# A change to a kernel

A Trainium2 kernel in raw Bass. Each change is traced through the code before it is run; then its result is given, and at the end why.

## The inputs

From the reference program:

~~~python
D_MODEL = 1024
BATCH = 1
SEQ = 1024
DEPTH = 1
MEM_LEN = 256
ROPE_THETA = 10000.0
MAX_POS_OFFSET = 1024
RET_HEADS = 4
RET_DK = 64
RET_DV = 64
RET_CHUNK = 128
RET_W = RET_HEADS * RET_DV
SGU_GROUPS = 4
SGU_DIM = 64
SGU_CHUNK = 128
SGU_W = SGU_GROUPS * SGU_DIM
MLA_HEADS = 8
MLA_Q_RANK = 256
MLA_KV_RANK = 128
MLA_NOPE = 64
MLA_ROPE = 32
MLA_V = 64
MLA_W = MLA_HEADS * MLA_V
ATTN_BLOCK = 128
D_MIX = RET_W + SGU_W + MLA_W
IN_COLS = 4 * RET_W + 2 * SGU_W + MLA_Q_RANK + MLA_KV_RANK + MLA_ROPE
XA_HEADS = 4
XA_DIM = 128
XA_W = XA_HEADS * XA_DIM
N_EXPERTS = 16
N_GROUPS = 4
EXPERTS_PER_GROUP = N_EXPERTS // N_GROUPS
TOP_K = 2
D_EXPERT = 256
DEEPNORM_ALPHA = (2 * DEPTH) ** 0.25
DEEPNORM_BETA = (8 * DEPTH) ** -0.25
LN_EPS = 1e-5
kernel_name = 'hybrid_retention_sgu_mla_moe'
~~~

The reference program's inputs, by name, type and shape:

~~~text
x: float32 [1, 1024, 1024]
mem: float32 [1, 256, 1024]
positions: int32 [1, 1024]
w_in: float32 [1, 1024, 1952]
w_out: float32 [1, 1024, 1024]
sgu_ln_g: float32 [1, 256]
sgu_ln_b: float32 [1, 256]
sgu_w: float32 [1, 4, 128, 128]
sgu_b: float32 [1, 4, 128]
mla_q_norm_g: float32 [1, 256]
mla_w_uq: float32 [1, 256, 768]
mla_kv_norm_g: float32 [1, 128]
mla_w_ukv: float32 [1, 128, 1024]
xa_wq: float32 [1, 1024, 512]
xa_wk: float32 [1, 1024, 512]
xa_wv: float32 [1, 1024, 512]
xa_wo: float32 [1, 512, 1024]
ln_mix_g: float32 [1, 1024]
ln_mix_b: float32 [1, 1024]
ln_xa_g: float32 [1, 1024]
ln_xa_b: float32 [1, 1024]
ln_moe_g: float32 [1, 1024]
ln_moe_b: float32 [1, 1024]
router_w: float32 [1024, 16]
router_bias: float32 [16]
expert_w_gate: float32 [1, 16, 1024, 256]
expert_w_up: float32 [1, 16, 1024, 256]
expert_w_down: float32 [1, 16, 256, 1024]
~~~

## The kernel

This version passes the check below. Parts that the changes do not touch are left out, as marked.

~~~python
import math
import concourse.bass as bass
import numpy as np
from concourse import mybir
f32 = mybir.dt.float32
f32r = mybir.dt.float32r
i32 = mybir.dt.int32
bf16 = mybir.dt.bfloat16
ACT = mybir.ActivationFunctionType
ALU = mybir.AluOpType
AX = mybir.AxisListType
P = 128
S, D = 1024, 1024
NT = S // P
KD = D // P
# ... lines 16 to 20 left out
MH, NOPE, ROPE, MV = 8, 64, 32, 64
MQ = NOPE + ROPE
QR, KVR = 256, 128
MW = MH * MV
XH, XD = 4, 128
XW = XH * XD
NE, NG, EG, DE = 16, 4, 4, 256
CAP = 176
SLOTS = NE * CAP
NOWHERE = 65535
ROW = D + NE + 4
R_HIGH, R_LOW = D + NE, D + NE + 1
RUN = [g * EG + e for e in range(EG) for g in range(NG)]
EPS = 1e-5
ALPHA = 2.0 ** 0.25
MLA_SCALE = MQ ** -0.5
XA_SCALE = XD ** -0.5
NEG = -1.0e30
CH_QK, CH_VG, CH_UV, CH_LAT = range(4)
CHUNK_W = [2 * RW, 2 * RW, 2 * SW, QR + KVR + ROPE]
CHUNK_AT = [0, 2 * RW, 4 * RW, 4 * RW + 2 * SW]
IN_COLS = sum(CHUNK_W)
C_ID, C_MASK, C_DEC, C_QDEC, C_INNER, C_ST, C_FREQ, C_TRI = 0, 128, 256, 768, 1024, 1280, 1282, 1346
# ... lines 44 to 49 stand in the diff
    lg = np.log1p(-(2.0 ** (-5.0 - np.arange(RH))))
    c[:, C_ID:C_ID + P] = np.eye(P)
    c[:, C_MASK:C_MASK + P] = np.where(r[None, :] <= r[:, None], 0.0, NEG)
    for h in range(RH):
        diff = r[None, :] - r[:, None]
        dec = np.where(diff >= 0, np.exp(lg[h] * np.maximum(diff, 0)), 0.0) * RD ** -0.5
        c[:, C_DEC + P * h:C_DEC + P * (h + 1)] = dec
        c[:, C_INNER + RD * h:C_INNER + RD * (h + 1)] = (np.exp(lg[h] * (P - 1 - r)) * RD ** -0.5)[:, None]
        rows = slice(RD * (h % 2), RD * (h % 2) + RD)
        c[rows, C_QDEC + P * (h // 2):C_QDEC + P * (h // 2) + P] = np.exp(lg[h] * (r + 1))[None, :]
        c[rows, C_ST + h // 2] = np.exp(lg[h] * P)
    fr, fm = ((10000.0 ** (-np.arange(0, d, 2, dtype=np.float32) / np.float32(d)).astype(np.float64))
              .astype(np.float32) for d in (RD, ROPE))
    c[:, C_FREQ:C_FREQ + NF] = np.concatenate([fr, fm, fm])[None, :]
    c[:, C_TRI:C_TRI + P] = (r[:, None] <= r[None, :])
    return c.astype(np.float32)
class Shared:
    pass
def placer(nc):
    def at(name, kib, shape, dt=f32):
        return nc.alloc_sbuf_tensor_at(name, shape, dt, offset=SBUF_BASE + int(kib * 1024))
# ... lines 71 to 73 left out
def project(nc, k):
    at, A = k.at, k.dram
    RAWX, RAWW = 4, 8
    xhi = at("xhi", 73, [P, KD, S], f32r)
    xlo = at("xlo", 105, [P, KD, S], f32r)
    whi = at("whi", 137, [P, KD, 512], f32r)
    wlo = at("wlo", 153, [P, KD, 512], f32r)
    xraw = at("xraw", 169, [P, RAWX, S])
    wraw = at("wraw", 185, [P, RAWW, 512])
# ... lines 83 to 114 left out
    with nc.psum_tensor("unit_ps", [P, 4, 512], f32) as ps, \
            nc.Block() as block:
        units = [(c, t) for c in (CH_QK, CH_LAT, CH_UV, CH_VG) for t in range(NT)]
# ... lines 118 to 132 left out
        def _(sp):
            for c in range(4):
                for s in range(KD):
# ... lines 136 to 144 left out
                    sp.dma_start(wraw[:, s, 0:w], A["w_in"][s * P:(s + 1) * P, o:o + w]).then_inc(w_loaded[s], 16)
# ... lines 146 to 159 left out
        def _(act):
            def split_w(c, s):
# ... lines 162 to 165 left out
                act.activation(whi[:, s, 0:w], wraw[:, s, 0:w], ACT.Copy).then_inc(w_hi_done, 1)
            for s in range(KD):
                act.wait_ge(x_loaded[s % RAWX], 16 * (s // RAWX + 1))
                act.activation(xhi[:, s, :], xraw[:, s % RAWX, :], ACT.Copy).then_inc(x_hi_done, 1)
# ... lines 170 to 176 left out
            for u, (c, t) in enumerate(units):
# ... lines 178 to 180 left out
                if c == CH_VG:
                    act.activation(k.rv[:, t, :], ps[:, b, 0:RW], ACT.Copy).then_inc(act_part, 1)
# ... lines 183 to 185 left out
                elif c == CH_UV:
                    act.activation(k.su[:, t, :], ps[:, b, 0:SW], ACT.Copy).then_inc(act_part, 1)
# ... lines 188 to 194 left out
        def _(pe):
            def part(u, s):
                c, t = units[u]
# ... lines 198 to 204 left out
                pe.matmul(o, hi, whi[:, s, 0:w], start=(s == 0), stop=False)
                pe.matmul(o, hi, wlo[:, s, 0:w], start=False, stop=False)
                last = pe.matmul(o, lo, whi[:, s, 0:w], start=False, stop=(s == KD - 1))
# ... lines 208 to 214 left out
            for u in range(BANKS, len(units)):
# ... lines 216 to 219 left out
        def _(dve):
# ... lines 221 to 225 left out
            def split_w(c, s):
# ... lines 227 to 229 left out
                dve.tensor_tensor(wlo[:, s, 0:w], wraw[:, s, 0:w], whi[:, s, 0:w].bitcast(f32), ALU.subtract)\
                   .then_inc(w_lo_done, 1)
            def reduce_angles(s):
# ... lines 233 to 241 left out
                elif s == 3:
                    link(dve.tensor_scalar(turns[:], ang[:], 1.0 / (2 * math.pi), magic, ALU.mult, ALU.add))
                    link(dve.tensor_scalar(turns[:], turns[:], magic, None, ALU.subtract))
# ... lines 245 to 260 left out
            for s in range(KD):
                dve.wait_ge(x_hi_done, s + 1)
                dve.tensor_tensor(xlo[:, s, :], xraw[:, s % RAWX, :], xhi[:, s, :].bitcast(f32), ALU.subtract)\
# ... lines 264 to 268 left out
            for u, (c, t) in enumerate(units):
# ... lines 270 to 274 left out
                if c == CH_QK:
# ... lines 276 to 282 left out
                    dve.tensor_tensor(o4[:, :, 0, :], a4[:, :, 0, :], b4[:, :, 1, :], ALU.subtract)
                    link(dve.tensor_tensor(o4[:, :, 1, :], b4[:, :, 0, :], a4[:, :, 1, :], ALU.add))
                elif c == CH_LAT:
# ... lines 286 to 289 left out
                    dve.tensor_tensor(k.kr[:, t, 0:16], ta[:, 0:16], tb[:, 16:32], ALU.subtract)
# ... lines 291 to 295 left out
                elif c == CH_UV:
# ... lines 297 to 300 left out
                    dve.tensor_scalar(ta[:, 0:SW], ps[:, b, SW:2 * SW], mv[:, 0:1], rs[:, 0:1], ALU.subtract, ALU.mult)\
# ... lines 302 to 329 left out
def prepare(nc, k):
    at, A, cst = k.at, k.dram, k.cst
# ... lines 332 to 342 left out
    qtok = at("q_tok", 89, [P, 2, MH, MQ])
    ta = at("mla_rope_a", 95, [P, MH, ROPE])
    tb = at("mla_rope_b", 96, [P, MH, ROPE])
    kd = at("ret_kd", 97, [P, 2, RH, RD])
    on = at("ret_on", 99, [P, RH, RD])
    ident = cst[:, C_ID:C_ID + P]
    HD = 4 * MQ
# ... lines 350 to 376 left out
    with nc.psum_tensor("banks2", [P, 8, 512], f32) as ps, \
# ... lines 378 to 380 left out
        def _(pe):
# ... lines 382 to 396 left out
            for t in range(NT):
# ... lines 398 to 416 left out
                for h in (0, 2, 1, 3):
                    r = slice(RD * (h % 2), RD * (h % 2) + RD)
# ... lines 419 to 449 left out
                for h in range(MH):
                    last = pe.transpose(ps[0:MQ, 3 + h // 4, (h % 4) * P:(h % 4 + 1) * P], qtok[:, b, h, :], ident)
                last.then_inc(q_t, 1)
        @block.scalar
        def _(act):
            def copy_latents(t):
                act.wait_ge(lat_t, t + 1)
                act.activation(lat[:, t % 2, :], ps[:, 0, 0:QR + KVR], ACT.Copy).then_inc(lat_copied, 1)
                act.wait_ge(qk_t, t + 1)
                if t >= 2:
                    act.wait_ge(qd_made, t - 1)
                act.activation(qkt[:, t % 2, :], ps[:, 1, :], ACT.Copy).then_inc(qk_copied, 1)
            copy_latents(0)
            for t in range(NT):
                tok = slice(t * P, (t + 1) * P)
                act.wait_ge(v_sum, t + 1)
                act.activation(k.v[:, t, :], ps[:, 2, :], ACT.Copy).then_inc(v_copied, 1)
                act.wait_ge(q_sum, t + 1)
                act.activation(qtok[:, t % 2, :, 0:NOPE].rearrange("p (j h) d -> p j h d", j=2),
                               ps[:, 3:5, 0:HD].rearrange("p j (h d) -> p j h d", d=MQ)[:, :, :, 0:NOPE], ACT.Copy)\
                   .then_inc(qn_copied, 1)
                if t + 1 < NT:
                    copy_latents(t + 1)
                act.wait_ge(kn_sum, t + 1)
                for j in range(2):
                    act.activation(k.kT[0:NOPE, j:MH:2, tok],
                                   ps[NOPE * j:NOPE * (j + 1), 5, :].rearrange("p (h t) -> p h t", t=P), ACT.Copy)\
# ... lines 477 to 483 stand in the diff
        def _(dve):
            chain = [0]
            def link(ins):
                chain[0] += 1
                ins.then_inc(dve_chain, 1)
                dve.wait_ge(dve_chain, chain[0])
            dve.memset(state[:], 0.0).then_inc(state_zeroed, 1)
            for t in range(NT):
                b = t % 2
                tok = slice(t * P, (t + 1) * P)
                dve.wait_ge(lat_copied, t + 1)
                dve.tensor_copy(k.kT[NOPE:MQ, :, tok], over(ps[0:ROPE, 0:1, 3 * P:4 * P], [ROPE, MH, P]))\
                   .then_inc(kr_copied, 1)
                dve.wait_ge(qk_copied, t + 1)
                if t:
                    dve.wait_ge(out_sum, t)
                dve.tensor_tensor(qdt[:], qkt[:, b, 0:2 * P], cst[:, C_QDEC:C_QDEC + 2 * P], ALU.mult).then_inc(qd_made, 1)
                dve.wait_ge(sc_sum, t + 1)
                decay = cst[:, C_DEC:C_DEC + RH * P].rearrange("p (h n) -> p h n", n=P)
                for j in range(2):
# ... lines 504 to 507 left out
                x = ps[:, 3:5, 0:HD].rearrange("p j (h d) -> p j h d", d=MQ)[:, :, :, NOPE:MQ]
# ... lines 509 to 515 left out
                dve.tensor_tensor(qtok[:, b, :, NOPE:NOPE + 16], ta[:, :, 0:16], tb[:, :, 16:32], ALU.subtract)
                dve.tensor_tensor(qtok[:, b, :, NOPE + 16:MQ], tb[:, :, 0:16], ta[:, :, 16:32], ALU.add).then_inc(q_rotated, 1)
# ... lines 518 to 522 left out
                    last = dve.bn_aggr(mv4[:, h, :], st4[:, h, :])
                last.then_inc(var_ready, 1)
                for g in range(SG):
                    dve.scalar_tensor_tensor(k.mixA[:, t, RW + g * SD:RW + (g + 1) * SD], ps[:, 7, RW + g * SD:RW + (g + 1) * SD],
                                             sgb[:, g:g + 1], k.su[:, t, g * SD:(g + 1) * SD], ALU.add, ALU.mult)
                if t + 1 < NT:
                    dve.wait_ge(kv_sum, t + 1)
                    for h in range(RH):
                        r = slice(RD * (h % 2), RD * (h % 2) + RD)
                        blk = ps[r, 6, (h // 2) * P + RD * (h % 2):(h // 2) * P + RD * (h % 2) + RD]
                        st = state[r, h // 2, r]
                        last = dve.scalar_tensor_tensor(st, st, cst[r, C_ST + h // 2:C_ST + h // 2 + 1], blk, ALU.mult, ALU.add)
                    last.then_inc(state_made, 1)
                    dve.wait_ge(rstd_ready, t + 1)
                    for h in range(RH):
                        last = dve.tensor_scalar(on[:, h, :], ps[:, 7, h * RD:(h + 1) * RD], mv4[:, h, 0:1], rs4[:, h:h + 1],
                                                 ALU.subtract, ALU.mult)
                    last.then_inc(out_taken, 1)
                    dve.wait_ge(out_taken, t + 1)
                    link(dve.scalar_tensor_tensor(k.mixA[:, t, 0:RW], on[:].rearrange("p h d -> p (h d)"), 0.5, k.sg[:, t, :],
# ... lines 543 to 549 stand in the diff
            chain = [0]
            def link(ins):
                chain[0] += 1
                ins.then_inc(pool_chain, 1)
                pool.wait_ge(pool_chain, chain[0])
            link(pool.memset(half4[:], -0.5))
            for t in range(NT):
                if t >= 2:
                    pool.wait_ge(kv_sum, t - 1)
                if t + 1 < NT:
                    pool.tensor_tensor(kd[:, t % 2].rearrange("p h d -> p (h d)"), k.qk[:, t, RW:2 * RW],
                                       cst[:, C_INNER:C_INNER + RW], ALU.mult).then_inc(kd_made, 1)
                pool.wait_ge(var_ready, t + 1)
                link(pool.tensor_scalar(ve4[:, :, None], mv4[:, :, 1:2], EPS, None, ALU.add))
                if t:
                    pool.wait_ge(out_taken, t)
                pool.tensor_tensor(rs4[:], ve4[:], half4[:], ALU.pow).then_inc(rstd_ready, 1)
def attend(nc, k):
    at, A, cst = k.at, k.dram, k.cst
    prob = at("prob", 12, [P, 2, 2, 4 * P])
    probT = at("prob_T", 20, [P, 2, 2, 4 * P])
    nmx = at("neg_max", 28, [P, 2, 2])
# ... lines 572 to 577 stand in the diff
    scored = k.sem("scored")
    max_ready = k.sem("max_ready")
    exps = k.sem("exps")
    p_t = k.sem("p_t")
    pT_copied = k.sem("pT_copied")
    pT_copied_act = k.sem("pT_copied_act")
    pv_done = k.sem("pv_done")
# ... lines 585 to 590 stand in the diff
            nc.psum_tensor("t_ps", [P, 2, 512], f32) as tps, \
            nc.psum_tensor("o_ps", [P, 2, 512], f32) as ops, \
# ... lines 593 to 605 stand in the diff
        @block.tensor
        def _(pe):
            def scores(u):
# ... lines 609 to 617 stand in the diff
                for j, (h, a, z) in enumerate(parts(u)):
                    if u:
                        pe.wait_ge(pT_copied if j == 0 else pT_copied_act, u)
                    for m in range(z - a):
                        last = pe.transpose(tps[:, j, m * P:(m + 1) * P], prob[:, u % 2, j, m * P:(m + 1) * P], ident)
                    last.then_inc(p_t, 1)
            def values(u):
                i, h0 = units[u]
                pe.wait_ge(pT_copied, u + 1)
                pe.wait_ge(pT_copied_act, u + 1)
                if h0 == 0 and i >= 2:
                    pe.wait_ge(o_taken, i - 1)
                if u == units.index((1, 0)):
                    pe.wait_ge(ret_normed, 1)
                for j, (h, a, z) in enumerate(parts(u)):
                    for m in range(a, z):
                        last = pe.matmul(ops[:, i % 2, h * MV:(h + 1) * MV], probT[:, u % 2, j, (m - a) * P:(m - a + 1) * P],
                                         k.v[:, m, h * MV:(h + 1) * MV], start=(m == 0), stop=(m == i))
                last.then_inc(pv_done, 1)
            n = len(units)
            for u in range(n + 2):
                if u < n:
                    scores(u)
                if 0 <= u - 2:
                    values(u - 2)
                if 0 <= u - 1 < n:
# ... lines 644 to 650 stand in the diff
                    if u >= 2:
                        act.wait_ge(p_t, 2 * (u - 1))
                    if i < 4:
                        for j in range(2):
                            act.activation(prob[:, u % 2, j, 0:(i + 1) * P], sps[:, u % 2, j, 0:(i + 1) * P], ACT.Exp,
                                           bias=nmx[:, u % 2, j:j + 1], accum_out=rsum[:, i, h + j:h + j + 1]).then_inc(exps, 1)
                    else:
                        act.activation(prob[:, u % 2].rearrange("p j n -> p (j n)")[:, 0:(i + 1) * P],
                                       sps[:, u % 2].rearrange("p j n -> p (j n)")[:, 0:(i + 1) * P], ACT.Exp,
                                       bias=nmx[:, u % 2, 0:1], accum_out=rsum[:, i, h:h + 1]).then_inc(exps, 2)
                if u >= 1:
                    v = u - 1
                    _, a, z = parts(v)[1]
                    act.wait_ge(p_t, 2 * (v + 1))
                    if v >= 2:
                        act.wait_ge(pv_done, v - 1)
                    act.activation(probT[:, v % 2, 1, 0:(z - a) * P], tps[:, 1, 0:(z - a) * P], ACT.Copy).then_inc(pT_copied_act, 1)
        @block.vector
        def _(dve):
            chain = [0]
# ... lines 671 to 674 left out
            def take(i):
                dve.wait_ge(pv_done, units.index((i + 1, 0)) if i + 1 < NT else len(units))
                link(dve.reciprocal(rinv[:, i, :], rsum[:, i, :]))
                dve.tensor_tensor(k.mixB[:, i, :].rearrange("p (h d) -> p h d", d=MV),
                                  ops[:, i % 2, :].rearrange("p (h d) -> p h d", d=MV),
                                  over(rinv[:, i, :, None], [P, MH, MV]), ALU.mult).then_inc(o_taken, 1)
            def end_retention():
                dve.wait_ge(k.ret_rstd_ready, NT)
                for h in range(RH):
                    last = dve.tensor_scalar(on[:, h, :], ret_ps[:, 7, h * RD:(h + 1) * RD], mv4[:, h, 0:1], rs4[:, h:h + 1],
                                             ALU.subtract, ALU.mult)
                last.then_inc(ret_normed, 1)
                dve.wait_ge(ret_normed, 1)
                dve.scalar_tensor_tensor(k.mixA[:, NT - 1, 0:RW], on[:].rearrange("p h d -> p (h d)"), 0.5, k.sg[:, NT - 1, :],
                                         ALU.mult, ALU.mult).then_inc(ret_gated, 1)
            for u in range(len(units) + 1):
                if u == 2:
                    end_retention()
                if u < len(units):
                    i, h = units[u]
                    dve.wait_ge(scored, u + 1)
                    s = sps[:, u % 2].rearrange("p j n -> p (j n)")
                    d = sps[:, u % 2, :, i * P:(i + 1) * P] if i < 4 else s[:, None, i * P:(i + 1) * P]
                    link(dve.tensor_tensor(d, d, over(cst[:, None, C_MASK:C_MASK + P], [P, d.shape[1], P]), ALU.add))
                    if u >= 2:
                        dve.wait_ge(exps, 2 * (u - 1))
                    if i < 4:
                        dve.tensor_reduce(nmx[:, u % 2, :], sps[:, u % 2, :, 0:(i + 1) * P], AX.X, ALU.max, negate=True).then_inc(max_ready, 1)
                    else:
                        dve.tensor_reduce(nmx[:, u % 2, 0:1], s[:, 0:(i + 1) * P], AX.X, ALU.max, negate=True).then_inc(max_ready, 1)
                if u >= 1:
                    v = u - 1
                    _, a, z = parts(v)[0]
                    dve.wait_ge(p_t, 2 * v + 1)
                    if v >= 2:
                        dve.wait_ge(pv_done, v - 1)
                    dve.tensor_copy(probT[:, v % 2, 0, 0:(z - a) * P], tps[:, 0, 0:(z - a) * P]).then_inc(pT_copied, 1)
                    if units[v][0] and v == units.index((units[v][0], 0)) + 1:
                        take(units[v][0] - 1)
# ... lines 714 to 720 stand in the diff
    mlo = at("mixT_lo", 20, [P, 2, KD, P], f32r)
    wraw = k.w_out_raw
    whi = at("wo_hi", 105, [P, KD, D], f32r)
    wlo = at("wo_lo", 137, [P, KD, D], f32r)
    g = at("ln1_g", 62, [P, D])
    b = at("ln1_b", 66, [P, D])
    st = at("ln1_st", 201.625, [P, 2, 6])
    mv = at("ln1_mv", 201.6875, [P, 2, 2])
    rs = at("ln1_rs", 201.75, [P, 2])
    half = at("ln1_half", 201.875, [P, 1])
    ident = cst[:, C_ID:C_ID + P]
    x1 = k.x1
    tmp = at("ln1_tmp", 202, [P, D])
    memT = k.memT
    rawq = at("wq_raw", 89, [P, KD, XW])
    q_hi, mem_loaded, q_loaded = k.sem("wq_hi_done"), k.sem("mem_loaded"), k.sem("wq_loaded")
    keys_sum = k.sem("keys_sum")
    loaded = k.sem("x_gains_loaded")
    w_hi, w_lo = k.sem("wo_hi_done"), k.sem("wo_lo_done")
    mix_t, m_hi, m_lo = k.sem("mix_t"), k.sem("mix_hi"), k.sem("mix_lo")
    summed, taken = k.sem("mix_summed"), k.sem("mix_taken")
    var_ready, rstd_ready = k.sem("ln1_var"), k.sem("ln1_rstd")
    dve_chain, pool_chain = k.sem("chain4"), k.sem("pool_chain4")
    with nc.psum_tensor("mixT_ps", [P, 2, 2, 512], f32) as tps, \
            nc.psum_tensor("mix_acc", [P, 2, 2, 512], f32) as acc, \
            nc.Block() as block:
        @block.sync
# ... lines 748 to 756 stand in the diff
            sp.wait_ge(mix_t, 4)
            sp.dma_start(memT[:], A["memT"].rearrange("(s p) n -> p s n", p=P)).then_inc(mem_loaded, 16)
            sp.wait_ge(mix_t, NT)
            sp.dma_start(rawq[:], A["xa_wq"].rearrange("(s p) n -> p s n", p=P)).then_inc(q_loaded, 16)
        @block.tensor
        def _(pe):
            def turn(t):
                if t >= 2:
                    pe.wait_ge(m_lo, t - 1)
                for j in range(KD):
                    src = k.mixA if j < 4 else k.mixB
                    last = pe.transpose(tps[:, t % 2, j // 4, (j % 4) * P:(j % 4 + 1) * P],
                                        src[:, t, (j % 4) * P:(j % 4 + 1) * P], ident)
                last.then_inc(mix_t, 1)
            turn(0)
            for t in range(NT):
                if t + 1 < NT:
                    turn(t + 1)
                pe.wait_ge(m_lo, t + 1)
                if t >= 2:
                    pe.wait_ge(taken, t - 1)
                for s in range(KD):
                    if t == 0:
                        pe.wait_ge(w_lo, s + 1)
                    hi, lo = mhi[:, t % 2, s, :], mlo[:, t % 2, s, :]
                    for j in range(2):
                        o, c = acc[:, t % 2, j, :], slice(512 * j, 512 * j + 512)
                        pe.matmul(o, hi, whi[:, s, c], start=(s == 0), stop=False)
                        pe.matmul(o, hi, wlo[:, s, c], start=False, stop=False)
                        last = pe.matmul(o, lo, whi[:, s, c], start=False, stop=(s == KD - 1))
                last.then_inc(summed, 1)
            pe.wait_ge(mem_loaded, 16)
            pe.wait_ge(k.kv_loaded, 16 * 2 * KD)
            for u in range(XH):
                for s in range(KD):
                    last = pe.matmul(tps[:, u // 2, u % 2, 0:MEM], k.wk[:, s, u * XD:(u + 1) * XD], memT[:, s, :],
                                     start=(s == 0), stop=(s == KD - 1))
                last.then_inc(keys_sum, 1)
        @block.scalar
        def _(act):
            for t in range(NT):
# ... lines 798 to 804 stand in the diff
                act.activation(mhi[:, t % 2].rearrange("p s c -> p (s c)"), tps[:, t % 2].rearrange("p j c -> p (j c)"), ACT.Copy)\
                   .then_inc(m_hi, 1)
            act.wait_ge(q_loaded, 16)
            act.wait_ge(summed, NT)
            for s in range(KD):
                act.activation(k.wq_hi[:, s, :], rawq[:, s, :], ACT.Copy).then_inc(q_hi, 1)
        @block.vector
        def _(dve):
            chain = [0]
            def link(ins):
                chain[0] += 1
                ins.then_inc(dve_chain, 1)
                dve.wait_ge(dve_chain, chain[0])
            def rest(t):
                dve.wait_ge(m_hi, t + 1)
                dve.tensor_tensor(mlo[:, t % 2].rearrange("p s c -> p (s c)"), tps[:, t % 2].rearrange("p j c -> p (j c)"),
                                  mhi[:, t % 2].rearrange("p s c -> p (s c)").bitcast(f32), ALU.subtract).then_inc(m_lo, 1)
            def norm(t):
                dve.wait_ge(rstd_ready, t + 1)
                link(dve.scalar_tensor_tensor(tmp[:], x1[:, t, 0:D], mv[:, t % 2, 0:1], g[:], ALU.subtract, ALU.mult))
                link(dve.scalar_tensor_tensor(x1[:, t, 0:D], tmp[:], rs[:, t % 2:t % 2 + 1], b[:], ALU.mult, ALU.add))
# ... lines 826 to 832 stand in the diff
                    rest(t + 1)
                dve.wait_ge(summed, t + 1)
                dve.scalar_tensor_tensor(x1[:, t, 0:D], x1[:, t, 0:D], ALPHA, acc[:, t % 2].rearrange("p j c -> p (j c)"), ALU.mult, ALU.add)\
                   .then_inc(taken, 1)
                dve.wait_ge(taken, t + 1)
                for j in range(2):
                    last = dve.bn_stats(st[:, j, :], x1[:, t, 512 * j:512 * j + 512])
                link(last)
                dve.bn_aggr(mv[:, t % 2, :], st[:].rearrange("p j c -> p (j c)")).then_inc(var_ready, 1)
                if t:
                    norm(t - 1)
            norm(NT - 1)
            for s in range(KD):
                dve.wait_ge(q_hi, s + 1)
                dve.tensor_tensor(k.wq_lo[:, s, :], rawq[:, s, :], k.wq_hi[:, s, :].bitcast(f32), ALU.subtract)
            for u in range(XH):
                dve.wait_ge(keys_sum, u + 1)
                dve.tensor_copy(k.xkT[:, u, :], tps[:, u // 2, u % 2, 0:MEM])
        @block.gpsimd
        def _(pool):
# ... lines 853 to 862 left out
def cross_attend(nc, k):
    at, A, cst = k.at, k.dram, k.cst
# ... lines 865 to 869 left out
    qT = at("xqT", 87, [P, XH, P])
# ... lines 871 to 879 left out
    o_loaded, w_hi, w_lo = k.sem("xwo_loaded"), k.sem("xwo_hi_done"), k.sem("xwo_lo_done")
# ... lines 881 to 921 left out
    scored, maxed, exps, scaled = k.sem("xscored"), k.sem("xmaxed"), k.sem("xexps"), k.sem("xscaled")
# ... lines 923 to 930 left out
    with nc.psum_tensor("x_tps", [P, 2, 512], f32) as tps, nc.psum_tensor("x_qps", [P, 512], f32) as qps, \
            nc.psum_tensor("x_sps", [P, 2, 512], f32) as sps, nc.psum_tensor("x_ops", [P, 512], f32) as ops, \
            nc.psum_tensor("x_acc", [P, 2, 512], f32) as acc, nc.Block(no_gpsimd_drain=True) as block:
        place_ps = [sps[:, 0, 0:4 * NE], qps[:, 128:128 + 2 * NE], qps[:, 192:192 + 2 * NE]]
        first_ps = [sps[:, 0, 0:2 * CAP], sps[:, 1, 0:2 * CAP], ops[:, 0:2 * CAP], acc[:, 0, 0:2 * CAP]]
        @block.sync
        def _(sp):
# ... lines 938 to 943 left out
            sp.wait_ge(w_lo, XH)
# ... lines 945 to 951 left out
        def _(pe):
# ... lines 953 to 978 left out
            def scores(t):
# ... lines 980 to 982 left out
                for h in range(XH):
                    last = pe.matmul(sps[:, h // 2, (h % 2) * MEM:(h % 2 + 1) * MEM], qT[:, h, :], k.xkT[:, h, :], start=True, stop=True)
                last.then_inc(scored, 1)
# ... lines 986 to 1036 left out
            def outputs(t):
                pe.wait_ge(o_lo, t + 1)
                if t == 0:
                    pe.wait_ge(w_lo, XH)
# ... lines 1041 to 1043 left out
                for s in range(XH):
                    for j in range(2):
                        o, c = acc[:, j, :], slice(512 * j, 512 * j + 512)
# ... lines 1047 to 1112 left out
        def _(act):
            def x_high(t):
# ... lines 1115 to 1117 left out
                act.activation(xhi[:].rearrange(flat), tps[:].rearrange(flat), ACT.Copy).then_inc(x_hi, 1)
            def copy_x2(t):
# ... lines 1120 to 1122 left out
                act.activation(x2T[:].rearrange("p s c -> p (s c)"), tps[:].rearrange(flat), ACT.Copy).then_inc(x2_copied, 1)
# ... lines 1124 to 1127 left out
            for t in range(NT + 1):
                if t:
# ... lines 1130 to 1132 left out
                    act.activation(probT[:].rearrange(flat), tps[:].rearrange(flat), ACT.Copy).then_inc(pT_taken, 1)
                if t < NT:
                    act.wait_ge(q_sum, t + 1)
                    act.activation(qtok[:], qps[:], ACT.Copy, scale=XA_SCALE).then_inc(q_taken, 1)
                if t:
# ... lines 1138 to 1140 left out
                    act.activation(ohi[:].rearrange(flat), ops[:], ACT.Copy).then_inc(o_hi, 1)
                if t < NT:
                    act.wait_ge(q_t, t + 1)
                    act.activation(qT[:].rearrange(flat), qps[:], ACT.Copy).then_inc(qT_taken, 1)
                if t >= 3:
                    copy_x2(t - 3)
                if t < NT:
# ... lines 1148 to 1150 left out
                    for h in range(XH):
                        act.activation(prob[:, h, :], sps[:, h // 2, (h % 2) * MEM:(h % 2 + 1) * MEM], ACT.Exp,
# ... lines 1153 to 1157 left out
                if t == 0:
                    for s in range(XH):
                        act.wait_ge(o_loaded, 16 * XH)
                        act.activation(k.xwo_hi[:, s, :], rawo[:, s, :], ACT.Copy).then_inc(w_hi, 1)
# ... lines 1162 to 1164 left out
            for c in range(4):
                act.wait_ge(first_sum, c + 1)
                act.activation(k.xgT[:, 2 * c:2 * c + 2, :], first_ps[c].rearrange("p (s c) -> p s c", c=CAP), ACT.Copy).then_inc(k.xgT_made, 1)
        @block.vector
        def _(dve):
# ... lines 1170 to 1174 left out
            def x_rest(t):
                dve.wait_ge(x_hi, t + 1)
                dve.tensor_tensor(xlo[:].rearrange(flat), tps[:].rearrange(flat), xhi[:].rearrange(flat).bitcast(f32), ALU.subtract)\
# ... lines 1178 to 1186 left out
            def norm(t):
# ... lines 1188 to 1190 left out
                link(dve.scalar_tensor_tensor(tmp[:], x1[:, t, 0:D], mv[:, t % 2, 0:1], g[:], ALU.subtract, ALU.mult))
# ... lines 1192 to 1202 left out
            def rank_experts(n):
                lo, hi = BATCHES[n]
                t = slice(lo, hi)
# ... lines 1206 to 1216 left out
            def choose(n):
                lo, hi = BATCHES[n]
                t = slice(lo, hi)
# ... lines 1220 to 1230 left out
            def number(n):
                lo, hi = BATCHES[n]
                t = slice(lo, hi)
# ... lines 1234 to 1244 left out
                link(dve.tensor_tensor(code[:, t, 1], code[:, t, 1], code[:, t, 0], ALU.subtract))
# ... lines 1246 to 1254 left out
            for t in range(NT + 1):
                if t:
                    dve.wait_ge(o_hi, t)
                    dve.tensor_tensor(olo[:].rearrange(flat), ops[:], ohi[:].rearrange(flat).bitcast(f32), ALU.subtract)\
                       .then_inc(o_lo, 1)
                if t < NT:
                    dve.wait_ge(scored, t + 1)
                    for j in range(2):
                        last = dve.tensor_reduce(nmx[:, 2 * j:2 * j + 2], sps[:, j, :].rearrange("p (h m) -> p h m", m=MEM), AX.X, ALU.max, negate=True)
# ... lines 1264 to 1274 left out
                if t == 0:
# ... lines 1276 to 1278 left out
                    for s in range(XH):
                        dve.wait_ge(w_hi, s + 1)
                        dve.tensor_tensor(k.xwo_lo[:, s, :], rawo[:, s, :], k.xwo_hi[:, s, :].bitcast(f32), ALU.subtract).then_inc(w_lo, 1)
# ... lines 1282 to 1295 left out
            link(dve.tensor_tensor(over_cap[:], sel[:], fits[:], ALU.subtract))
# ... lines 1297 to 1338 left out
def experts(nc, k):
    at, A, cst = k.at, k.dram, k.cst
# ... lines 1341 to 1389 left out
    with nc.psum_tensor("rowsT_ps", [P, 3, 512], f32) as tps, nc.psum_tensor("h_ps", [P, 2, 512], f32) as hps, \
            nc.psum_tensor("y_ps", [P, 3, 512], f32) as yps, nc.Block(no_gpsimd_drain=True) as block:
        @block.sync
        def _(sp):
            k.any_over["sp"] = sp.value_load(k.over_flag[0:1, 0:1], min_val=0, max_val=2 * S)
# ... lines 1395 to 1419 left out
        def _(pool):
            k.any_over["pool"] = pool.value_load(k.over_flag[0:1, 0:1], min_val=0, max_val=2 * S)
# ... lines 1422 to 1445 left out
            def step(n, h, e, b, last):
# ... lines 1447 to 1457 left out
                for c in range(2):
                    hold(out_made, n(2, c + 3))
                    pool.indirect_dma_start(A["out"], bass.IndirectOffsetOnAxis(ap=ids[0:ROWS[c], b, c, 1:2], axis=0), o[c][:], None,
                                            bounds_check=S - 1, oob_is_err=False).then_inc(out_scattered, 16)
# ... lines 1462 to 1466 left out
        def _(pe):
# ... lines 1468 to 1477 left out
            def step(n, h, e, b, last):
                pe.wait_ge(x_done, n(1, 1))
                pe.wait_ge(gu_loaded[b], h(16, 16))
                for m in range(2):
                    pe.wait_ge(hmul, n(2, m + 1))
                    for gu in range(2):
                        w = slice(gu * DE + m * P, gu * DE + (m + 1) * P)
# ... lines 1485 to 1487 left out
                if last:
                    k.any_over["pe"] = pe.value_load(k.over_flag[0:1, 0:1], min_val=0, max_val=2 * S)
# ... lines 1490 to 1512 left out
        def _(act):
            k.any_over["act"] = act.value_load(k.over_flag[0:1, 0:1], min_val=0, max_val=2 * S)
            def rows_over():
                for j in range(2):
                    act.activation(xT[:, 4 * j:4 * j + 4, 0:P], tps[:, j, :].rearrange("p (s c) -> p s c", c=P), ACT.Copy)
                act.activation(xT[:, :, P:CAP], tps[:, 2, 0:KD * B1].rearrange("p (s c) -> p s c", c=B1), ACT.Copy).then_inc(x_done, 1)
            def split_down(b):
                for s in range(4):
                    act.activation(dn_hi[:, b, s, :], dn_raw[:, s, :], ACT.Copy).then_inc(dn_hi_done, 1)
# ... lines 1522 to 1525 left out
            def step(n, h, e, b, last):
                for m in range(2):
# ... lines 1528 to 1532 left out
                    act.activation(hhi[:, m, :], hh[:, m, :], ACT.Copy).then_inc(hhi_done, 1)
# ... lines 1534 to 1547 left out
        def _(dve):
            k.any_over["dve"] = dve.value_load(k.over_flag[0:1, 0:1], min_val=0, max_val=2 * S)
            def split_down(b, n):
                for s in range(4):
                    dve.wait_ge(dn_hi_done, n(4, s + 1))
                    dve.tensor_tensor(dn_lo[:, b, s, :], dn_raw[:, s, :], dn_hi[:, b, s, :].bitcast(f32), ALU.subtract).then_inc(dn_lo_done, 1)
# ... lines 1554 to 1556 left out
            def put_out(n):
                dve.wait_ge(rstd_made, n(1, 1))
                dve.wait_ge(out_free, n(1, 1))
                for c in range(2):
                    r = slice(0, ROWS[c])
# ... lines 1562 to 1575 left out
            def step(n, h, e, b, last):
                for m in range(2):
# ... lines 1578 to 1580 left out
                    dve.tensor_tensor(hlo[:, m, :], hh[:, m, :], hhi[:, m, :].bitcast(f32), ALU.subtract).then_inc(hlo_done, 1)
# ... lines 1582 to 1588 left out
                for u, (c, j) in enumerate(UNITS):
                    r, f = slice(0, ROWS[c]), slice(512 * j, 512 * j + 512)
# ... lines 1591 to 1593 left out
                for c in range(2):
                    r = slice(0, ROWS[c])
                    dve.wait_ge(z_made, n(4, 2 * c + 6))
                    dve.scalar_tensor_tensor(nmean[r, c:c + 1], zsum[r, c, 0:1], zsum[r, c, 1:2], share[r, :], ALU.add, ALU.mult).then_inc(mean_made, 1)
                for c in range(2):
                    r = slice(0, ROWS[c])
# ... lines 1600 to 1610 left out
def overflow(nc, k):
    at, A, cst = k.at, k.dram, k.cst
# ... lines 1613 to 1639 left out
    with nc.psum_tensor("ovT_ps", [P, 2, 512], f32) as tps, nc.psum_tensor("ov_h_ps", [P, 512], f32) as hps, \
            nc.psum_tensor("ov_y_ps", [P, 2, 512], f32) as yps, nc.Block(no_gpsimd_drain=True) as block:
# ... lines 1642 to 1696 left out
        def _(act):
            with act.If(k.any_over["act"] > 0):
                def tile(n, e, t):
# ... lines 1700 to 1704 left out
                    act.activation(ysb[:], yps[:].rearrange("p j c -> p (j c)"), ACT.Copy, scale=wgt[:]).then_inc(y_out, 1)
                over_all(act, lambda e: None, tile)
        @block.vector
        def _(dve):
            with dve.If(k.any_over["dve"] > 0):
# ... lines 1710 to 1729 left out
                for t in range(NT):
# ... lines 1731 to 1738 left out
                    dve.scalar_tensor_tensor(tmp[:], x, mv[:, 0:1], g[:], ALU.subtract, ALU.mult).then_inc(chain, 1)
                    dve.wait_ge(chain, 4 * t + 3)
                    dve.wait_ge(rstd_made, t + 1)
                    dve.scalar_tensor_tensor(x, tmp[:], rs[:], b_[:], ALU.mult, ALU.add).then_inc(out_made, 1)
                    dve.wait_ge(out_made, t + 1)
                    dve.sem_inc(chain, 1)
def program(nc, A, upto=99):
    k = Shared()
    k.dram = A
    k.at = at = placer(nc)
    k.sem = nc.alloc_semaphore
    k.cst = at("constants", 0, [P, C_COLS])
    k.sin = at("sin", 6, [P, NT, NF])
    k.cos = at("cos", 8, [P, NT, NF])
    k.qk = at("qk", 12, [P, NT, 2 * RW])
    k.rv = at("rv", 28, [P, NT, RW])
    k.sg = at("sg", 36, [P, NT, RW])
    k.su = at("su", 44, [P, NT, SW])
    k.sv = at("sv", 52, [P, NT, SW])
    k.cq = at("cq", 60, [P, NT, QR])
    k.ckv = at("ckv", 68, [P, NT, KVR])
    k.kr = at("kr", 72, [P, NT, ROPE])
# ... lines 1761 to 1769 stand in the diff
    k.gq, k.gkv, k.sgb = at("q_norm_g", 10, [P, 2]), at("kv_norm_g", 10.0625, [P, 1]), at("sgu_bias", 10.125, [P, SG])
    k.up_loaded, k.up_ready = k.sem("up_loaded"), k.sem("up_ready")
    k.x1 = at("x1", 169, [P, NT, ROW])
    k.wk, k.wv, k.kv_loaded = at("xa_wk_raw", 30, [P, KD, XW]), at("xa_wv_raw", 46, [P, KD, XW]), k.sem("kv_loaded")
    k.wq_hi, k.wq_lo = at("wq_hi", 105, [P, KD, XW], f32r), at("wq_lo", 121, [P, KD, XW], f32r)
    k.xwo_hi, k.xwo_lo = at("xwo_hi", 137, [P, XH, D], f32r), at("xwo_lo", 153, [P, XH, D], f32r)
    k.memT = at("memT", 73, [P, KD, MEM])
    k.xkT, k.xv = at("xkT", 12, [P, XH, MEM]), at("xv", 16, [P, 2, XW])
    k.xs_dram = nc.dram_tensor("slot_rows", [SLOTS, ROW], f32).ap()
    k.z_dram = nc.dram_tensor("slot_sums", [SLOTS, D], f32).ap()
    k.rows_scattered, k.rows_zeroed = k.sem("rows_scattered"), k.sem("rows_zeroed")
    k.slot = at("slots", 11, [P, NT, 2], i32)
    k.any_over = {}
    k.over_flag = at("over_flag", 11.0625, [1, 1], i32)
    k.comb_over = at("combine_over", 11.125, [P, NT, NE])
    k.xgT, k.xgT_made = at("xgT", 137, [P, KD, CAP]), k.sem("first_xgT_made")
    k.e_gu = at("e_gate_up", 105, [P, 2, KD, 512])
    k.e_dn = at("e_down_raw", 89, [P, 4, 512])
    k.gu_loaded, k.dn_loaded = [k.sem("gate_up_loaded_even"), k.sem("gate_up_loaded_odd")], k.sem("down_loaded")
    k.g3, k.b3 = at("ln3_g", 97, [P, D]), at("ln3_b", 101, [P, D])
# ... lines 1790 to 1793 left out
        def sem(name):
            used.append(nc.alloc_semaphore(name))
            return used[-1]
        k.sem, k.used = sem, used
        f(nc, k)
    return k
def layouts(x, mem, positions, w_in, w_out, sgu_ln_g, sgu_ln_b, sgu_w, sgu_b,
# ... lines 1801 to 1808 left out
    a["xT"] = c(np.transpose(x[0]).reshape(KD, P, S))
# ... lines 1810 to 1815 left out
    kv = mla_w_ukv[0].reshape(KVR, MH, 2, NOPE)
# ... lines 1817 to 1819 left out
    a["w_out"] = c(w_out[0])
# ... lines 1821 to 1828 left out
def kernel(**inputs):
# ... lines 1830 to 1834 left out
    aps["out"] = nc.dram_tensor("out", [S, D], f32, kind="ExternalOutput").ap()
    program(nc, aps)
    r = run_bass_kernel_spmd(nc, [arrays], core_ids=[0])
    return r.results[0]["out"].reshape(1, S, D)
~~~

## The check

Each version is built for the chip and then run in the instruction-level simulator with its race detector on. The run must end, and the outputs must be finite and agree with the reference within bounds. A version can fail by a data race, a semaphore race, a deadlock, NaN or inf, wrong values, a read of memory that it has not written, or a refusal by the build. The simulator fills memory that was never written with NaN and refuses most reads of bytes that still belong to an earlier tile.

## Change 1, to the kernel above

~~~diff
--- before.py
+++ after.py
@@ -44,6 +44,7 @@
 C_COLS = 1474
 NF = 64
 SBUF_BASE = 16640
+W_OUT_EARLY = 6
 def constants():
     c = np.zeros((P, C_COLS), np.float64)
     r = np.arange(P)
@@ -477,7 +478,7 @@
                        .then_inc(kn_copied, 1)
                 act.wait_ge(q_t, t + 1)
                 for j in range(2 if t + 1 < NT else 1):
-                    act.activation(k.qT[0:MQ, 4 * j:4 * j + 4, tok],
+                    act.activation(k.qT[0:MQ, t, 4 * j:4 * j + 4, :],
                                    ps[0:MQ, 3 + j, :].rearrange("p (h t) -> p h t", t=P), ACT.Copy, scale=MLA_SCALE)\
                        .then_inc(qT_copied, 1)
         @block.vector
@@ -543,7 +544,7 @@
                                                   ALU.mult, ALU.mult))
                 else:
                     dve.wait_ge(q_t, NT)
-                    dve.tensor_scalar(k.qT[0:MQ, 4:8, tok], ps[0:MQ, 4, :].rearrange("p (h t) -> p h t", t=P), MLA_SCALE, None, ALU.mult)\
+                    dve.tensor_scalar(k.qT[0:MQ, t, 4:8, :], ps[0:MQ, 4, :].rearrange("p (h t) -> p h t", t=P), MLA_SCALE, None, ALU.mult)\
                        .then_inc(qT_copied, 1)
         @block.gpsimd
         def _(pool):
@@ -572,6 +573,11 @@
     rsum = at("row_sum", 28.0625, [P, NT, MH])
     rinv = at("row_inv", 28.5, [P, NT, MH])
     zeros = at("zeros", 185, [P, ROW])
+    k_hi = at("k_hi", 30, [P, MH, S], f32r)
+    q_hi = at("q_hi", 189.25, [P, 2, MH, P], f32r)
+    k_lo = at("k_lo", 105, [P, MH, S], f32r)
+    q_lo = at("q_lo", 137, [P, NT, MH, P], f32r)
+    SPLIT = 3
     ident = cst[:, C_ID:C_ID + P]
     units = [(i, h) for i in range(NT) for h in range(0, MH, 2 if i < 4 else 1)]
     older = len(k.used)
@@ -585,6 +591,8 @@
     o_taken = k.sem("o_taken")
     dve_chain, zeroed = k.sem("chain3"), k.sem("zeroed")
     ret_normed, ret_gated = k.sem("ret_normed"), k.sem("ret_gated")
+    k_hi_made, q_hi_made, q_lo_made, k_lo_made, k_old_lo_made = (
+        k.sem(n) for n in ("k_hi_made", "q_hi_made", "q_lo_made", "k_lo_made", "k_old_lo_made"))
     on, mv4, rs4, ret_ps = k.ret_last
     nc.clear_and_free_semaphores([s for s in k.used[:older] if s is not k.ret_rstd_ready])
     with nc.psum_tensor("s_ps", [P, 2, 2, 512], f32) as sps, \
@@ -593,13 +601,15 @@
             nc.Block() as block:
         @block.sync
         def _(sp):
-            sp.wait_ge(ret_gated, 1)
-            for s in range(KD):
-                sp.dma_start(k.w_out_raw[:, s, :], A["w_out"][s * P:(s + 1) * P, :]).then_inc(k.w_out_loaded, 16)
+            for s in range(W_OUT_EARLY, KD):
+                sp.dma_start(k.w_out_raw[s], A["w_out"][s * P:(s + 1) * P, :]).then_inc(k.w_out_loaded, 16)
             sp.wait_ge(zeroed, 1)
             for t in range(SLOTS // P):
                 sp.dma_start(k.xs_dram[t * P:(t + 1) * P, :], zeros[:]).then_inc(k.rows_zeroed, 16)
                 sp.dma_start(k.z_dram[t * P:(t + 1) * P, :], zeros[:, 0:D]).then_inc(k.rows_zeroed, 16)
+            for s in range(W_OUT_EARLY):
+                sp.wait_ge(scored, units.index((s + 1, 0)))
+                sp.dma_start(k.w_out_raw[s], A["w_out"][s * P:(s + 1) * P, :]).then_inc(k.w_out_loaded, 16)
         def parts(u):
             i, h = units[u]
             return [(h, 0, i + 1), (h + 1, 0, i + 1)] if i < 4 else [(h, 0, 4), (h, 4, i + 1)]
@@ -609,9 +619,19 @@
                 i = units[u][0]
                 if u >= 2:
                     pe.wait_ge(exps, 2 * (u - 1))
+                if i == SPLIT:
+                    pe.wait_ge(k_old_lo_made, units[u][1] // 2 + 1)
+                if i >= SPLIT and units[u][1] == 0:
+                    pe.wait_ge(q_lo_made, i - SPLIT + 1)
+                    pe.wait_ge(k_lo_made, i - SPLIT + 1)
                 for j, (h, a, z) in enumerate(parts(u)):
-                    last = pe.matmul(sps[:, u % 2, j, 0:(z - a) * P], k.qT[0:MQ, h, i * P:(i + 1) * P], k.kT[0:MQ, h, a * P:z * P],
-                                     start=True, stop=True)
+                    out, keys = sps[:, u % 2, j, 0:(z - a) * P], slice(a * P, z * P)
+                    if i < SPLIT:
+                        last = pe.matmul(out, k.qT[0:MQ, i, h, :], k.kT[0:MQ, h, keys], start=True, stop=True)
+                    else:
+                        pe.matmul(out, q_hi[0:MQ, i % 2, h, :], k_hi[0:MQ, h, keys], start=True, stop=False)
+                        pe.matmul(out, q_hi[0:MQ, i % 2, h, :], k_lo[0:MQ, h, keys], start=False, stop=False)
+                        last = pe.matmul(out, q_lo[0:MQ, i, h, :], k_hi[0:MQ, h, keys], start=False, stop=True)
                 last.then_inc(scored, 1)
             def turn(u):
                 pe.wait_ge(exps, 2 * (u + 1))
@@ -644,7 +664,26 @@
                     turn(u - 1)
         @block.scalar
         def _(act):
+            def keys_high(t):
+                if t == 0:
+                    act.wait_ge(ret_gated, 1)
+                tok = slice(t * P, (t + 1) * P)
+                act.activation(k_hi[0:MQ, :, tok], k.kT[0:MQ, :, tok], ACT.Copy).then_inc(k_hi_made, 1)
+            def queries_high(t):
+                if t - 2 >= SPLIT:
+                    act.wait_ge(scored, units.index((t - 1, 0)))
+                act.activation(q_hi[0:MQ, t % 2], k.qT[0:MQ, t], ACT.Copy).then_inc(q_hi_made, 1)
+            early = {4: 0, 5: 1, 6: 2, 8: SPLIT}
             for u in range(len(units) + 1):
+                if u in early:
+                    keys_high(early[u])
+                if u == 9:
+                    queries_high(SPLIT)
+                if u < len(units) and SPLIT <= units[u][0] < NT - 1:
+                    if units[u][1] == 2:
+                        keys_high(units[u][0] + 1)
+                    if units[u][1] == 4:
+                        queries_high(units[u][0] + 1)
                 if u < len(units):
                     i, h = units[u]
                     act.wait_ge(max_ready, u + 1)
@@ -714,7 +753,29 @@
             take(NT - 1)
         @block.gpsimd
         def _(pool):
+            def keys_low(t):
+                pool.wait_ge(k_hi_made, t + 1)
+                tok = slice(t * P, (t + 1) * P)
+                pool.tensor_tensor(k_lo[0:MQ, :, tok], k.kT[0:MQ, :, tok], k_hi[0:MQ, :, tok].bitcast(f32), ALU.subtract)\
+                    .then_inc(k_lo_made, 1)
+            def queries_low(t):
+                pool.wait_ge(q_hi_made, t - SPLIT + 1)
+                pool.tensor_tensor(q_lo[0:MQ, t], k.qT[0:MQ, t], q_hi[0:MQ, t % 2].bitcast(f32), ALU.subtract)\
+                    .then_inc(q_lo_made, 1)
             pool.memset(zeros[:], 0.0).then_inc(zeroed, 1)
+            pool.wait_ge(k_hi_made, SPLIT)
+            for h in range(0, MH, 2):
+                pool.wait_ge(scored, units.index((SPLIT - 1, h)) + 1)
+                heads, tok = slice(h, h + 2), slice(0, SPLIT * P)
+                pool.tensor_tensor(k_lo[0:MQ, heads, tok], k.kT[0:MQ, heads, tok], k_hi[0:MQ, heads, tok].bitcast(f32), ALU.subtract)\
+                    .then_inc(k_old_lo_made, 1)
+                if h == 0:
+                    keys_low(SPLIT)
+                if h == 2:
+                    queries_low(SPLIT)
+            for t in range(SPLIT + 1, NT):
+                keys_low(t)
+                queries_low(t)
 def mix_out(nc, k):
     at, A, cst = k.at, k.dram, k.cst
     mhi = at("mixT_hi", 12, [P, 2, KD, P], f32r)
@@ -748,9 +809,9 @@
         def _(sp):
             for t in range(NT):
                 sp.dma_start(x1[:, t, 0:D], A["x"][t * P:(t + 1) * P, :]).then_inc(loaded, 16)
+            sp.wait_ge(w_lo, KD)
             sp.dma_start(g[:], over(A["ln_mix_g"], [P, D])).then_inc(loaded, 16)
             sp.dma_start(b[:], over(A["ln_mix_b"], [P, D])).then_inc(loaded, 16)
-            sp.wait_ge(w_lo, KD)
             for s in range(KD):
                 sp.dma_start(k.wk[:, s, :], A["xa_wk"][s * P:(s + 1) * P, :]).then_inc(k.kv_loaded, 16)
                 sp.dma_start(k.wv[:, s, :], A["xa_wv"][s * P:(s + 1) * P, :]).then_inc(k.kv_loaded, 16)
@@ -798,7 +859,7 @@
                 if t == 1:
                     act.wait_ge(k.w_out_loaded, 16 * KD)
                     for s in range(KD):
-                        act.activation(whi[:, s, :], wraw[:, s, :], ACT.Copy).then_inc(w_hi, 1)
+                        act.activation(whi[:, s, :], wraw[s], ACT.Copy).then_inc(w_hi, 1)
                 act.wait_ge(mix_t, t + 1)
                 if t >= 2:
                     act.wait_ge(summed, t - 1)
@@ -826,7 +887,7 @@
             rest(0)
             for s in range(KD):
                 dve.wait_ge(w_hi, s + 1)
-                dve.tensor_tensor(wlo[:, s, :], wraw[:, s, :], whi[:, s, :].bitcast(f32), ALU.subtract).then_inc(w_lo, 1)
+                dve.tensor_tensor(wlo[:, s, :], wraw[s], whi[:, s, :].bitcast(f32), ALU.subtract).then_inc(w_lo, 1)
             dve.wait_ge(loaded, 160)
             for t in range(NT):
                 if t + 1 < NT:
@@ -1761,9 +1822,11 @@
     k.mixA = at("mix_ret_sgu", 73, [P, NT, RW + SW])
     k.mixB = at("mix_mla", 89, [P, NT, MW])
     k.kT = at("mla_kT", 105, [P, MH, S])
-    k.qT = at("mla_qT", 137, [P, MH, S])
+    k.qT = at("mla_qT", 137, [P, NT, MH, P])
     k.v = at("mla_v", 169, [P, NT, MW])
-    k.w_out_raw, k.w_out_loaded = at("w_out_raw", 30, [P, KD, D]), k.sem("w_out_loaded")
+    k.w_out_tail, k.w_out_loaded = at("w_out_tail", 62, [P, KD - W_OUT_EARLY, D]), k.sem("w_out_loaded")
+    w_out_head = at("w_out_head", 137, [P, W_OUT_EARLY, D])
+    k.w_out_raw = [w_out_head[:, s, :] if s < W_OUT_EARLY else k.w_out_tail[:, s - W_OUT_EARLY, :] for s in range(KD)]
     k.wuq = at("w_uq", 192, [P, QR // P, MH * MQ])
     k.wukv = at("w_ukv", 198, [P, 2 * MW])
     k.wsg = at("sgu_wT", 202, [P, SG, P])
~~~

### Trace

**Step 1, the hunks.**
- `W_OUT_EARLY = 6` is a new constant.
- Two hunks in prepare index `k.qT` as `[0:MQ, t, heads, :]` instead of `[0:MQ, heads, tok]`.
- attend gains buffers k_hi (30), q_hi (189.25), k_lo (105), q_lo (137), and `SPLIT = 3`.
- Five semaphores are added.
- SP loads w_out rows 6 and 7 at once with no `ret_gated` wait; rows 0 to 5 come later, behind `scored`.
- PE scores use three f32r matmuls for i >= 3.
- ACT gains keys_high and queries_high.
- Pool gains keys_low, queries_low and the old-key loop.
- mix_out moves the gain loads behind `w_lo`, and `wraw[s]` becomes a list entry.
- program reshapes qT and splits w_out_raw into a tail at 62 and a head at 137.

**Step 2, addresses in KiB.**
- k_hi is 8*1024*4 B = 32, so 30–62.
- k_lo is 105–137, exactly kT. q_lo is 137–169, exactly qT, with 4 per block t.
- q_hi is 2*8*128*4 B = 8, so 189.25–197.25. zeros is 1044*4 = 4176 B from 185, ending at 189.08; v ends at 185. Neither touches q_hi.
- w_out_tail is 62–70. w_out_head is 137–161, with row block s exactly on q_lo block s.

The change therefore works in place in three spots: k_lo over kT, q_lo over qT, and w_out_head over q_lo. In mix_out, `wo_lo` (137–169) also lies on w_out_head.

**Step 3, qT layout.** ACT writes [96, 4, 128] from a PSUM view `"p (h t) -> p h t"` of the same shape, and DVE writes heads 4:8 at t = 7 likewise. The readers use `k.qT[0:MQ, i, h, :]`, `k.qT[0:MQ, t]` and q_lo at `[i, h]`. No printed line keeps the old indexing.

**Step 4, unit numbers.** Blocks i = 0..3 have 4 units each (u 0–3, 4–7, 8–11, 12–15). Blocks 4..7 have 8 each, starting at 16, 24, 32 and 40. The total is 48.

**Step 5, can k_hi overwrite live bytes?** 30–62 held rv, sg, su, sv and part of cq. In attend the printed reader is `k.sg[:, NT - 1, :]` in end_retention, which increments ret_gated. ACT's keys_high(0), at u = 4, first does `act.wait_ge(ret_gated, 1)`. DVE reaches end_retention at u = 2 and needs only ret_rstd_ready, so there is no cycle. rsum (28.06) and rinv (28.5–28.75) stay below 30. The q_hi write comes later on ACT, hence also after ret_gated.

**Step 6, the tail load without a wait.** 62–70 held cq and ckv, which feed prepare. No printed attend line reads them. on sits at 99; the addresses of mv4 and rs4 are left out, though bytes inside live cq or ckv would already be contested in prepare. The load depends on prepare's Block being finished, as does prob at 12 over qk.

**Step 7, old keys in place.** Does Pool overwrite kT while PE still reads it? For h = 0 Pool waits `k_hi_made` 3 and `scored` 8 + 1 = 9, so unit (2,0), with heads 0 and 1, is finished. Later units of block 2 read heads 2 and up, and from i = 3 PE does not read kT. For h = 6 it waits scored 12, the last unit of block 2. The token range 0:384 matches i < 3. ACT's reads of tiles 0..2 precede k_hi_made 3. In and out are the same pattern, so the subtraction is elementwise in place.

**Step 8, keys_low(t) for t >= 3.** `pool.wait_ge(k_hi_made, t + 1)`: ACT makes tiles 0, 1, 2, 3 at u = 4, 5, 6, 8, then 4..7 at (3,2), (4,2), (5,2), (6,2). The counts 4..8 match. PE with i < 3 never reads these tiles.

**Step 9, PE waits.**
- u = 12: k_old_lo_made 1, q_lo_made 1, k_lo_made 1.
- u = 13, 14, 15: k_old_lo_made 2, 3, 4, so all heads' old tiles are covered.
- u = 16: both made-counts 2. u = 40: 5, the last of tiles 3..7.

Each k_lo increment follows the matching k_hi, so every k_hi operand is covered through Pool.

**Step 10, deadlock.** Pool reaches queries_low(3) after scored 10 and needs q_hi_made 1, from ACT's u = 9. ACT gets there after its u = 8 pass, which waits p_t 16, from PE's turn(7) in PE trip 8. Nothing there depends on scores(12). For block 4, keys_high(4) is at u = 13 and queries_high(4) at u = 14, both before those units' exps. scores(16) waits exps 30, for units 0..14, which is later still. For block 7 they come at units (6,2) = 34 and (6,4); PE needs them at 40. No cycle.

**Step 11, q_hi slots.** t = 3 takes slot 1, 4 takes 0, 5 takes 1. queries_high(5) waits `scored` 16, so block 3 has been scored; PE had waited q_lo_made 1, so Pool's read of slot 1 is over too. t = 6 waits 24 and t = 7 waits 32. t = 4 is slot 0's first use, and its skipped wait is right.

**Step 12, w_out_head against queries.** For s = 0 SP waits scored 4, the end of block 0's reads. For s = 3 it waits 16, and q_lo[3] is dead; ACT's and Pool's accesses to that block lie behind PE's wait. For s = 5 it waits 32. Blocks 6 and 7 (161–169) are not loaded over. w_out_loaded is only waited at 128, all eight loads, so no partial count matters.

**Step 13, mix_out.** wlo[s] for s < 6 is written over wraw[s]. ACT's copy has read it, because DVE waits `w_hi` s + 1; equal addresses make the DVE subtraction safe. g (62–66) and b (66–70) overwrite the tail, and now wait for w_lo 8. DVE gives all eight w_lo before `loaded` 160 = 16*10, so no cycle arises. x1 at 169 overlaps q_hi only after attend's Block.

**Step 14, legality and numbers.** Pool operands are SBUF only and start at partition 0. Each j of sps is its own bank; `start=True` is on the first of three matmuls, N <= 512. Only the last increments scored, and matmuls complete in program order as the Trainium skill's TensorE page states. hi·hi + hi·lo + lo·hi is the same scheme project uses, leaving out only lo·lo. Whether the builder accepts Pool writing f32r is not stated in the Trainium skill; the operand form matches the DVE splits. Five more semaphores are added, but the total cannot be formed.

**Step 15, weighing.** No fault was found. The riskiest access is Pool writing k_lo over kT heads still in use by block 2, closed by `pool.wait_ge(scored, units.index((SPLIT - 1, h)) + 1)`. The remaining doubt is the builder on f32r from Pool and the left-out addresses. The forecast is a pass.

Verdict before the run: it passes the check (chance of passing: 87 in 100).

### Result

The version passed the check. It also gave the right result on a Trainium2 chip.

## Why change 1 passed

A near version failed with a semaphore race:

~~~text
SemaphoreRace: Activation (I-3918) increments semaphore 166:k_hi_made from 0 to 1 but is not ordered after Pool (I-2708), which cleared it: on hardware the increment may land before that and be discarded.
~~~

From that version to this one:

~~~diff
--- before.py
+++ after.py
@@ -579,6 +579,4 @@
     q_lo = at("q_lo", 137, [P, NT, MH, P], f32r)
     SPLIT = 3
-    k_hi_made, q_hi_made, q_lo_made, k_lo_made, k_old_lo_made = (
-        k.sem(n) for n in ("k_hi_made", "q_hi_made", "q_lo_made", "k_lo_made", "k_old_lo_made"))
     ident = cst[:, C_ID:C_ID + P]
     units = [(i, h) for i in range(NT) for h in range(0, MH, 2 if i < 4 else 1)]
@@ -594,4 +592,6 @@
     dve_chain, zeroed = k.sem("chain3"), k.sem("zeroed")
     ret_normed, ret_gated = k.sem("ret_normed"), k.sem("ret_gated")
+    k_hi_made, q_hi_made, q_lo_made, k_lo_made, k_old_lo_made = (
+        k.sem(n) for n in ("k_hi_made", "q_hi_made", "q_lo_made", "k_lo_made", "k_old_lo_made"))
     on, mv4, rs4, ret_ps = k.ret_last
     nc.clear_and_free_semaphores([s for s in k.used[:older] if s is not k.ret_rstd_ready])
~~~

The place that could most easily have broken is where the five new semaphores are created. `older = len(k.used)` records how many exist at that point, and `nc.clear_and_free_semaphores([s for s in k.used[:older] if s is not k.ret_rstd_ready])` clears and frees that prefix. In this version the line `k_hi_made, q_hi_made, q_lo_made, k_lo_made, k_old_lo_made = (` stands after `older` is taken, so the slice leaves all five out.

In the near version the same assignment stood right after `SPLIT = 3`, before `older`. The names were therefore in `k.used[:older]`, and attend cleared semaphores that it was about to use. The message names the pair: Activation I-3918 takes `k_hi_made` from 0 to 1, likely in `keys_high(0)`, and Pool I-2708 cleared it, likely for that call.

Program order in the source does not order two engines. Before its increment ACT waits on `ret_gated`; DVE gives that after `k.ret_rstd_ready`, whose increments Pool issued in prepare, ahead of the clear. So that chain does not pass through the clear.

The rule comes from the message: an increment that is to count after the clear must be ordered after it, or it may be discarded. The slice that decides membership is in the code. The near version on a chip: not run.

The trace in hindsight. Step 7 closes the riskiest overwrite, kT by k_lo, with the per-head `scored` waits 9 to 12, and steps 8 to 13 recount correctly.

One gap: step 1 says "Five semaphores are added" and step 14 counts them only against a total; no step asks on which side of `older = len(k.used)` they are made, which is what the near version got wrong.

The result settles step 14's doubts: the build accepts Pool writing f32r and the five extra semaphores fit. Step 6 rested partly on the left-out addresses of mv4 and rs4; the run reports no conflict there, and the chip gave the right result.

To carry over. When a change adds semaphores to a phase that clears a recorded prefix of a list such as `k.used[:older]`, check that each new one is created after the count is taken. Otherwise leave it out of the list that is cleared and freed, as the code does with `k.ret_rstd_ready`.
